# A change to a kernel

A Trainium2 kernel in raw Bass. Each change is traced through the code before it is run; then its result is given, and at the end why.

## The inputs

From the reference program:

~~~python
D_MODEL = 2048
BATCH = 1
SEQ = 256
DEPTH = 1
DEC_BATCH = 8
DEC_SEQ = 8
PAST_LEN = 2048
PAGE_SIZE = 128
SSM_WIDTH = 1024
SSM_GROUP_SIZE = 16
SSM_GROUPS = SSM_WIDTH // SSM_GROUP_SIZE
SSM_STATE = 64
DT_MIN = 0.001
DT_MAX = 0.1
HEAD_DIM = 128
HEADS_PER_GROUP = 4
WINDOWS = (128, 512, 2048)
DILATIONS = (1, 4, 16)
N_DIL_GROUPS = len(WINDOWS)
N_ATTN_HEADS = N_DIL_GROUPS * HEADS_PER_GROUP
QKV_WIDTH = N_ATTN_HEADS * HEAD_DIM
ATTN_OUT_WIDTH = HEADS_PER_GROUP * HEAD_DIM
ATTN_Q_BLOCK = 128
IN_SPLITS = (SSM_WIDTH, SSM_WIDTH + QKV_WIDTH, SSM_WIDTH + 2 * QKV_WIDTH,
             SSM_WIDTH + 3 * QKV_WIDTH, SSM_WIDTH + 3 * QKV_WIDTH + D_MODEL)
IN_WIDTH = SSM_WIDTH + 3 * QKV_WIDTH + 2 * D_MODEL
PEER_HEADS = 8
PEER_N_KEYS = 128
PEER_EXPERTS = PEER_N_KEYS ** 2
PEER_TOPK = 16
PEER_HALF_DIM = 128
PEER_QUERY_DIM = 2 * PEER_HALF_DIM
PEER_TOKEN_BLOCK = 128
DEEPNORM_ALPHA = (2.0 * DEPTH) ** 0.25
DEEPNORM_BETA = (8.0 * DEPTH) ** -0.25
LN_EPS = 1e-5
~~~

The reference program's inputs, by name, type and shape:

~~~text
x_prompt: float32 [1, 256, 2048]
x_sample: float32 [8, 8, 2048]
cache_kv_w128: float32 [8, 128, 2, 4, 128]
cache_kv_w512: float32 [8, 512, 2, 4, 128]
cache_kv_w2048: float32 [8, 2048, 2, 4, 128]
state_ssm: float32 [8, 64, 64, 2]
w_in: float32 [2048, 9728]
ssm_log_dt: float32 [64]
ssm_a_re: float32 [64, 64]
ssm_a_im: float32 [64, 64]
ssm_b_re: float32 [64, 64, 16]
ssm_b_im: float32 [64, 64, 16]
ssm_c_re: float32 [64, 16, 64]
ssm_c_im: float32 [64, 16, 64]
ssm_d: float32 [1024]
ssm_w_glu: float32 [1024, 1024]
w_branch_ssm: float32 [1024, 2048]
w_branch_attn: float32 [512, 2048]
w_out: float32 [2048, 2048]
ln1_g: float32 [2048]
ln1_b: float32 [2048]
peer_w_q: float32 [2048, 2048]
peer_sub_keys_1: float32 [128, 128]
peer_sub_keys_2: float32 [128, 128]
peer_u: float32 [16384, 2048]
peer_v: float32 [16384, 2048]
ln2_g: float32 [2048]
ln2_b: float32 [2048]
~~~

## The kernel

This version passes the check below. Parts that the changes do not touch are left out, as marked.

~~~python
from contextlib import ExitStack, contextmanager
import numpy as np
import concourse.bass as bass
from concourse import mybir
F32 = mybir.dt.float32
I32 = mybir.dt.int32
U32 = mybir.dt.uint32
ALU = mybir.AluOpType
ACT = mybir.ActivationFunctionType
AX = mybir.AxisListType
P = 128
D = 2048
KT = D // P
SEQ = 256
NB, NS = 8, 8
SAMPLE = NB * NS
T = SEQ + SAMPLE
PT = SEQ // P
HALF = D // 2
# ... lines 20 to 28 left out
QKV_TILES = 3 * NHEAD
CLASSES = (1, 4, NS)
CBLK = sum(CLASSES)
PAIRS = NJ // 2
LANES = 4
SPLIT = 5
CPARTS = ((0, 4), (4, 7), (7, 10), (10, CBLK))
CRING = len(CPARTS)
CSTEPS = NB // 2
CACHE_W = LANES * 4 * P
SUBS = 2 * len(CPARTS) * CSTEPS
FAR = 1.0e30
PH, PK, PTOP = 8, 128, 16
EXPERTS = PH * PTOP
HEADS = PT * PH
H_DVE = 3
H_ACT = KT - H_DVE
PAIRED = PH // 2
EA = PAIRED * PTOP
LAG = 2
AHEAD = 24
ROWS = HEADS * PTOP
DIAGS = 4
URING, VRING = 4, 8
VA = 4
ALPHA = 2.0 ** 0.25
EPS = 1e-5
NEG = -3.0e38
ROUND = 1.5 * 2.0 ** 23
TWO_PI_HI = 6.28125
TWO_PI_LO = 2.0 * float(np.pi) - TWO_PI_HI
PI_SAFE = 3.1415925
RING = 4
WSLOT = KT * P
PER_HEAD = 3 * NG
N_PRE = 8
N_SSM = N_PRE + 3 * QUADS
SSM_ORDER = [("u", 0)]
for _q in range(QUADS):
    SSM_ORDER += [("head", 2 * _q)] + ([("u", _q + 1)] if _q + 1 < QUADS else []) + [("head", 2 * _q + 1)]
SSM_AT = {t: n for n, t in enumerate(SSM_ORDER)}
assert N_PRE + len(SSM_ORDER) == N_SSM
FILL = 4
O_FILL = N_PRE + 2 * QUADS
N_X = QUADS + QKV_TILES
N_GLU = N_X + QUADS // 2
A_GS, A_GA, A_BS = 0, KT, 2 * KT
A_BA = A_BS + QUADS
A_OUT = A_BA + NJ
A_Q = A_OUT + KT
A_ALL = A_Q + KT
N_B = N_GLU + A_ALL
N_MERGE = N_B + 3 * KT
N_OUT = N_MERGE + KT
N_ALL = N_OUT + KT
assert N_GLU % RING == 0 and A_ALL % RING == 0
_R, _U = list(range(RING)), list(range(RING, 2 * RING))
HOME = (_U[:2] + _R) * 5 + _U[:2]
HOME += _U[2:] + _R + _U[:2] + _R
HOME += (_U + _R) * ((A_ALL - A_OUT) // (2 * RING))
assert len(HOME) == A_ALL and HOME[-RING:] == _R
BEFORE = [max((b for b in range(c) if HOME[b] == HOME[c]), default=None) for c in range(A_ALL)]
TURN = [HOME[:c].count(HOME[c]) + (N_GLU // RING if HOME[c] < RING else 0) + 1 for c in range(A_ALL)]
RING_USES = N_GLU // RING + HOME.count(0)
assert all(HOME.count(k) == HOME.count(0) for k in _R)
LAST_IN = [max(c for c in range(A_ALL) if HOME[c] == k) for k in range(2 * RING)]
SLOTS_B = 2 * KT
A_PRE = 6
QPARTS = KT // 2
A_DOTS = [4] * 4 + [3] * 12 + [2] * 3 + [0] * 13
A_ADDS = [0, 0, 0, 1] + [2] * 12 + [1] * 3 + [2, 1] * 5 + [1] + [1, 0]
N_ADDS = 2
U_HOMES, M_HOMES = [VRING + k for k in range(URING)], [VA, VA + 1]
V_HOME = list(range(VA)) * 11
V_HOME += U_HOMES + list(range(VA)) + U_HOMES[:3]
V_HOME += M_HOMES + U_HOMES[3:] + list(range(VA)) + U_HOMES[:2]
assert len(V_HOME) == EA
V_BEFORE = [max((b for b in range(e) if V_HOME[b] == V_HOME[e]), default=None) for e in range(EA)]
V_TURN = [V_HOME[:e].count(V_HOME[e]) + (EA // URING if V_HOME[e] >= VRING else 0) + 1 for e in range(EA)]
V_USES = [V_HOME.count(k) for k in range(VRING)]
# ... lines 109 to 115 stand in the diff
assert U_TO[-1] == EA and V_WIDE < V_TO[-1] + N_ADDS <= EA
assert min(i for i in range(SLOTS_B) if V_TO[i] > V_WIDE) > min(i for i in range(SLOTS_B) if U_TO[i] == EA)
LATE = 8
TOP_1, TOP_2 = 4, 16
HEAD_DOTTED = [next(i for i in range(SLOTS_B) if U_TO[i] >= (h + 1) * PTOP) for h in range(PAIRED)]
assert all(V_TO[i] <= PTOP * sum(d < i for d in HEAD_DOTTED) for i in range(SLOTS_B))
FILLS = N_X - N_SSM
HEAD_EVAC = [max(N_SSM, N_SSM - O_FILL + PER_HEAD * (j + 1)) for j in range(NJ)]
assert HEAD_EVAC[PAIRS - 1] == N_SSM and HEAD_EVAC[-1] == N_X
SLOTS = 12
assert FILLS == SLOTS
GATES_AT = {0: (0,), 1: (1,), 3: (2,), 5: (3,), 6: (4,), 7: (5,), 8: (6, 7)}
class Chain:
    def __init__(self, eng, sem):
        self.eng, self.sem, self.done, self.base, self.i, self.per = eng, sem, 0, 0, None, 0
    def link(self, ins):
        self.done += 1
        ins.then_inc(self.sem, 1)
        if self.i is None:
            self.eng.wait_ge(self.sem, self.done)
        else:
            self.eng.wait_ge(self.sem, self.i * self.per + self.done)
    @contextmanager
    def loop(self, steps, per):
        base = self.done
        with self.eng.Fori(0, steps) as i:
            self.i, self.per = i, per
            yield i
        assert self.done - base == per, (self.done - base, per)
        self.i, self.done = None, base + steps * per
class Region:
    def __init__(self, arena, lo, hi):
        self.arena, self.at, self.hi = arena, lo, hi
    def take(self, *shape):
        n = int(np.prod(shape))
        lo = self.at
        self.at += n + n % 2
        assert self.at <= self.hi, (self.at, self.hi, shape)
        v = self.arena[:, lo:lo + n]
        if len(shape) > 1:
            c = "abcd"[:len(shape)]
            v = v.rearrange(f"p ({' '.join(c)}) -> p {' '.join(c)}", **dict(zip(c[1:], shape[1:])))
        return v
def spread(ap, dim, n):
    shape = list(ap.shape)
    return ap.unsqueeze(dim).to_broadcast(shape[:dim] + [n] + shape[dim:])
def layer_kernel(nc, A, O):
    with ExitStack() as ctx:
        COLS = 53200
        arena = ctx.enter_context(nc.sbuf_tensor("arena", [P, COLS], F32))
        ps = ctx.enter_context(nc.psum_tensor("ps", [P, 8, 512], F32))
        def sem(name):
            return ctx.enter_context(nc.semaphore(name))
        r = Region(arena, 0, COLS)
        xT = r.take(KT, T)
        ring = r.take(RING, WSLOT)
        ident = r.take(P)
        lo_qkv = r.at
        qkv = r.take(QKV_TILES, T)
        lo_g = r.at
        gT = r.take(QUADS, T)
        lo_a = r.at
        r = Region(arena, lo_a, COLS)
        rot = r.take(2, STILES, SEQ)
        hi_rot = r.at
        mag = r.take(STILES)
        fre_z, fim_z = (r.take(STILES + PER_QUAD) for _ in range(2))
        fre, fim = fre_z[:, 0:STILES], fim_z[:, 0:STILES]
        h0m = r.take(STILES, 2, NB)
        rotx = r.take(2, 2, T)
        magx = r.take(2, T)
        mask = r.take(T)
        lo_m = r.at
        m1 = r.take(2, T)
        m2 = r.take(2, T)
        gw = r.take(2, T)
        hs = r.take(2, 2, T)
        hi_m = r.at
        uq = r.take(2, T)
        ypre = r.take(T)
        braw = r.take(2, P)
        craw = r.take(2, P)
        bbq = r.take(2, P)
        btq = r.take(2, P)
        ccq = r.take(2, P)
        dskip = r.take(QUADS)
        lo_fin = COLS - STILES * 2 * NFIN
        assert r.at <= lo_fin
        fin = Region(arena, lo_fin, COLS).take(STILES, 2, NFIN)
        r = Region(arena, lo_qkv + 8 * T, lo_g)
        half = r.take(2, STILES, SEQ // 2)
        r = Region(arena, lo_m, hi_m)
        s_h0 = r.take(STILES, 2, NB)
        s_dt, s_are, s_aim, s_x, s_n, s_r, s_u, s_sin, s_cos, s_br, s_bi, s_den, s_p, s_q = (
            r.take(STILES) for _ in range(14))
        r = Region(arena, lo_a, hi_rot)
        cache = r.take(CRING, CACHE_W)
        lo_qz = r.at
        qz0 = [r.take(NB * 40) for _ in range(2)]
        qz1 = [r.take(NB * 136) for _ in range(2)]
        qz2 = [r.take(SAMPLE * 33) for _ in range(2)]
        hi_qz = r.at
        pt0 = r.take(NG, P)
        pt1 = r.take(NG * PT, P)
        r = Region(arena, hi_rot, COLS)
        so = r.take(QUADS, T)
        dist = r.take(NG, SEQ)
        dist_c = r.take(NG, P)
        dist_n = r.take(NG, SAMPLE)
        slopes = r.take(NJ, NG)
        slopes_s = r.take(PAIRS, NG)
        vtok = r.take(PT, NG, P)
        vnew = r.take(NG, P)
        s0 = r.take(NG, P)
        sc = r.take(NG, P)
        sn = r.take(NG, SAMPLE)
        scn = arena[:, r.at - NG * (P + SAMPLE):r.at]
        st = r.take(3, 4)
        sig = r.take(2, T)
        s1 = r.take(NG, SEQ)
        ptc = r.take(NG, P)
        ptn = r.take(NG, SAMPLE)
        osamp = r.take(P)
        assert r.at <= lo_fin
        def at(lo, *shape):
            return Region(arena, lo, COLS).take(*shape)
        segs = [lo_qkv + (PER_HEAD * j + 1) * T for j in range(NJ)]
        ub = [at(lo, D) for lo in segs]
        diag = at(segs[0] + D, DIAGS, P)
        qh = at(segs[1] + D, 2, SEQ)
        r = Region(arena, segs[2] + D, segs[2] + 8 * T)
        k12 = r.take(2, PK)
        adiag = r.take(P)
        joined = r.take(P)
        r = Region(arena, segs[3] + D, segs[3] + 8 * T)
        pairs = r.take(SAMPLE)
        onesm = r.take(P)
        iota = r.take(PTOP)
        ln1 = r.take(2, KT)
        lo_v = lo_a
        lo_acc = lo_v + (VA - 1) * D
        lo_h = lo_acc + D
        lo_m = lo_h + D
        lo_gg = lo_m + 2 * D
        assert lo_gg + D == hi_rot
        vb = [at(lo_g, D)] + [at(lo_v + k * D, D) for k in range(VA - 1)] + [
            at(lo_m, D), at(lo_m + D, D), at(0, D), at(D, D)]
        acc_a, htok_a = at(lo_acc, D), at(lo_h, D)
        def v_home(e):
            return (vb + ub)[V_HOME[e]]
        def prompt_u_slot(n):
            return (U_FIRST + n) % URING
        r = Region(arena, lo_v, lo_acc)
        y_a, h_a = r.take(HALF), r.take(HALF)
        hT_a = r.take(KT, SAMPLE)
        q_a = r.take(HALF)
        qT_a = r.take(2 * PAIRED, P)
        x_a = r.take(HALF)
        r = Region(arena, lo_acc, lo_m)
        sig_a = r.take(2, HALF)
        prod_a = r.take(2, HALF)
        r = Region(arena, lo_m, lo_gg)
        m_a = r.take(HALF)
        mT_a = r.take(KT, SAMPLE)
        g1_a, b1_a = r.take(HALF), r.take(HALF)
        mT = at(lo_m, KT, SEQ)
        sq = mT
        yt, yt_a = at(2 * D, D), at(3 * D, HALF)
        g2, b2 = at(lo_acc, D), at(lo_h, D)
        r = Region(arena, (VRING - VA) * D, lo_qkv)
        ln2_rows, one_row = r.take(2 * D)[0:1], r.take(P)[0:1]
        r = Region(arena, lo_gg, hi_rot)
        gsg = r.take(2, 2, SEQ)
        gp = r.take(2, 2, SEQ)
        htok = [at(hi_rot, D), at(lo_gg, D)]
        lo_sx = hi_rot + QUADS * T
        sx = at(lo_sx, PT, 2 * PH, PK)
        sx_a = at(lo_sx, 2 * PAIRED, PK)
        rest = at(lo_sx, HALF)
        r = Region(arena, lo_sx + HALF, lo_sx + D)
        var, rv, rs, nt = (r.take(SEQ) for _ in range(4))
        r = Region(arena, lo_sx + PT * 2 * PH * PK, COLS)
        v16 = r.take(2, PTOP)
        i16 = r.take(2, PTOP)
        if16 = r.take(2, PTOP)
        t16 = r.take(PTOP)
        p16 = r.take(PTOP)
        ab = r.take(2, PTOP)
        abf = r.take(2, PTOP)
        e12 = r.take(2, PTOP)
        gsum = r.take(PAIRED)
        gsum_b, ginv = r.take(HEADS), r.take(1)
        oh = r.take(2, PTOP, PTOP)
        cand = r.take(PTOP, PTOP)
        sc2 = r.take(2, PK)
        eidx = r.take(PT, EXPERTS)
        gate = r.take(PT, EXPERTS)
        idxs = r.take(2, 2, 8)
        act_ = r.take(2 * PTOP)
        gel = r.take(HEADS, PTOP)
        wgt = r.take(PTOP)
        eidx_a, gate_a, act_a, gel_a, wgt_a = (r.take(EA) for _ in range(5))
        bns = r.take(4, 6)
        bna = r.take(2)
        bnx = r.take(2)
        lnr = r.take(4)
        wsem = [sem(f"weights_{k}") for k in range(RING)]
        csem = wsem + [sem(f"chunks_{k}") for k in range(RING)]
        chunk_at = [ring[:, k, :] for k in range(RING)] + ub
        first_stored = sem("first_heads_stored")
        used = sem("tile_multiplied")
        evac = sem("tile_evacuated")
        x_in = [sem(f"x_in_{c}") for c in range(4)]
        small_in = sem("ssm_small_in")
        dvc, poc = sem("dve_chain"), sem("pool_chain")
        su_dt, su_trig, su_rot, su_act = sem("dt"), sem("trig"), sem("tables"), sem("setup_act")
        su_arg = sem("trig_args")
        idx_ready = sem("expert_indices")
        b_in, c_in = sem("b_in"), sem("c_in")
        bb_ready, bt_done, bt_ready = sem("b_scaled"), sem("b_transposed"), sem("b_staged")
        cc_ready = sem("c_staged")
        bu_ready, bu_free = sem("bu_ready"), sem("bu_free")
        rotx_ready, magx_ready = sem("rotx_ready"), sem("magx_ready")
        h_ready, y_done, fin_done = sem("h_ready"), sem("y_done"), sem("final_copied")
        ypre_ready, g_ready = sem("ypre_ready"), sem("gelu_ready")
        stored = sem("outputs_stored")
        sig_ready, so_ready, glu_done = sem("glu_sigmoid"), sem("s5_out"), sem("glu_multiplied")
        att_in = sem("attention_constants")
        cache_in = [sem(f"cache_in_{k}") for k in range(CRING)]
        cache_used = sem("cache_used")
        qz_zero, qs_ready, qz_ready = sem("qz_zero"), sem("qs"), sem("qz")
        vt_done, vt_ready = sem("v_transposed"), sem("v_token_major")
        sc0_done, sc1_done = sem("scores_0"), sem("scores_1")
        mx, ex = sem("softmax_max"), sem("softmax_exp")
        p_ready = sem("probabilities")
        pt_done, pt_ready = sem("p_transposed"), sem("p_staged")
        o_done, o_ready = sem("attended"), sem("attention_out")
        os_ready = sem("sample_attention_staged")
        sg_ready, merged = sem("gates_sigmoid"), sem("merged")
        ln_in = sem("ln1_in")
        resid, mean_done, cent, sq_ready, var_done = (
            sem("residual"), sem("mean"), sem("centred"), sem("squared"), sem("variance"))
        rv_ready, rs_ready, nrm, h_done = sem("rv"), sem("rsqrt"), sem("normed"), sem("h_feature")
        h_rest = sem("h_last_features")
        qh_ready, psc_done, sx_ready = sem("query_staged"), sem("subkey_scores"), sem("scores_out")
        a_in, a_sig, a_m = sem("sample_in"), sem("sample_gates"), sem("sample_merged")
        a_t, a_tr, a_h, packed = (
            sem("sample_transposed"), sem("sample_staged"), sem("sample_h"), sem("sample_h_packed"))
        a_q, a_sxd, a_sx = sem("sample_queries"), sem("sample_subkeys"), sem("sample_scores")
        stat_in, stat_done = sem("half_statistics"), sem("statistics_joined")
        a_sq, a_rt = sem("sample_variance"), sem("sample_rsqrt")
        a_idx, a_gelu, a_summed = sem("sample_indices"), sem("sample_gelu"), sem("sample_summed")
        ua_used, va_used, a_f, ya_ready = (
            sem("sample_u_used"), sem("sample_v_used"), sem("sample_f"), sem("sample_y"))
        ht_done, ht_ready = sem("h_transposed"), sem("h_token_major")
        peer_in = sem("peer_small_in")
        gd_ready, ge_ready = sem("gate_diff"), sem("gate_exp")
        usem = [sem(f"u_rows_{k}") for k in range(URING)]
        vsem = [sem(f"v_rows_{k}") for k in range(VRING)]
# ... lines 375 to 386 left out
        def _(sp):
# ... lines 388 to 402 left out
            for n in range(RING, N_PRE):
                sp.wait_ge(used, n - RING + 1)
# ... lines 405 to 410 left out
            for m, (kind, x) in enumerate(SSM_ORDER):
                sp.wait_ge(used, N_PRE + m - RING + 1)
# ... lines 413 to 422 left out
            for n in range(N_SSM, N_SSM + RING - 1):
                sp.wait_ge(used, n - RING + 1)
# ... lines 425 to 433 left out
            for n in range(N_SSM + RING - 1, N_GLU):
                sp.wait_ge(used, n - RING + 1)
# ... lines 436 to 441 left out
            def chunks(lo, hi):
                for c in range(lo, hi):
                    k = HOME[c]
                    if BEFORE[c] is not None:
                        sp.wait_ge(used, N_GLU + BEFORE[c] + 1)
                    elif k < RING:
                        sp.wait_ge(used, N_GLU - RING + k + 1)
# ... lines 449 to 455 left out
            def stream(lo, hi):
                assert (hi - lo) % RING == 0 and lo % RING == 0
                with sp.Fori(0, (hi - lo) // RING) as i:
                    for k in range(RING):
                        sp.wait_ge(used, i * RING + (lo - RING + k + 1))
# ... lines 461 to 473 left out
            for hh in range(2):
                for c in range(2):
                    sp.dma_start(htok_a[hh * SAMPLE:(hh + 1) * SAMPLE, c * HALF:(c + 1) * HALF],
                                 h_a[c * SAMPLE:(c + 1) * SAMPLE, :]).then_inc(packed, 16)
            chunks(A_Q + 2 * RING, A_ALL)
            for n in range(N_B, N_MERGE):
                sp.wait_ge(used, n - RING + 1)
# ... lines 481 to 485 left out
            stream(N_OUT + RING, N_ALL)
            sp.wait_ge(used, N_ALL)
            sp.dma_start(ln2_rows, A["ln2"]).then_inc(l2_in, 16)
            sp.wait_ge(ya_ready, 1)
            for c in range(2):
                sp.dma_start(O["y"][SEQ:T, c * HALF:(c + 1) * HALF],
                             yt_a[c * SAMPLE:(c + 1) * SAMPLE, :]).then_inc(y_out, 16)
            for a in range(PT):
                for c in range(2):
                    sp.wait_ge(y_ready, 2 * a + c + 1)
                    sp.dma_start(O["y"][a * P:(a + 1) * P, c * HALF:(c + 1) * HALF],
                                 yt[:, c * HALF:(c + 1) * HALF]).then_inc(y_out, 16)
            sp.wait_ge(y_out, (2 + 2 * PT) * 16)
        @block.tensor
        def _(pe):
            for s, n in ((y_done, 2), (psc_done, 2), (v_used2, VRING), (bt_done, 1), (bu_ready, 1)):
# ... lines 502 to 506 left out
            for n in range(N_PRE):
# ... lines 508 to 515 left out
                ins.then_inc(used, 1)
            def tile(kind, x, parts=(0, 1)):
# ... lines 518 to 525 left out
                if 1 in parts:
                    ins.then_inc(used, 1)
# ... lines 528 to 572 left out
            def heads_tile(f, parts=(0, 1)):
# ... lines 574 to 579 left out
                if 1 in parts:
                    ins.then_inc(used, 1)
            def gate_tile(m):
# ... lines 583 to 591 left out
                matmuls(ps[:, 7, 0:T], lambda t: s[:, t, :], lambda t: gT[:, t, :],
                        QUADS).then_inc(used if m % 2 else glu_done, 1)
# ... lines 594 to 599 left out
            def values_transposed(p, hh):
# ... lines 601 to 606 left out
                for a in range(PT):
# ... lines 608 to 632 left out
            def window(lane, b, g, c):
                hh, half = lane // 2, lane % 2
                z, wide, at = ((qz0, 160, 32 * b), (qz1, 544, 128 * b + 32 * c), (qz2, 1056, 32 * (NS * b + c)))[g]
                return z[hh][:, half * wide + at:half * wide + at + 32]
            def cached(p, n, lo):
# ... lines 638 to 641 left out
                for blk in range(c0, c1):
                    g = 0 if blk == 0 else 1 if blk < SPLIT else 2
                    c = blk - (0, 1, SPLIT)[g]
                    at = lo + (g * P if lo == 0 else 0)
                    for lane in range(LANES):
                        ins = pe.matmul(ps[32 * lane:32 * lane + 32, 6, at:at + P], window(lane, b, g, c),
# ... lines 648 to 656 left out
            def probabilities_transposed(p, hh):
# ... lines 658 to 663 left out
                for g in range(NG):
                    for a in range(PT):
                        t = g * PT + a
# ... lines 667 to 669 left out
            def attended(p, hh):
# ... lines 671 to 675 left out
                for t in range(NG * PT):
                    ins = pe.matmul(ps[:, 0, P:SEQ], vtok[:, t % PT, t // PT, :], pt1[:, t, :],
                                    start=False, stop=(t == NG * PT - 1), skip_group_check=True)
# ... lines 679 to 697 left out
            def halves(bank, lhs, chunk, first):
                for b in range(2):
                    for c in range(2):
                        ins = pe.matmul(ps[c * SAMPLE:(c + 1) * SAMPLE, bank + b, :], lhs,
                                        chunk[:, c * HALF + b * 512:c * HALF + (b + 1) * 512],
                                        start=first, stop=True, skip_group_check=True)
                return ins
            def sample_product(n, steps, bank, lhs, first=0):
                for t in range(first, steps):
                    k = HOME[n + t]
                    pe.wait_ge(csem[k], 16 * TURN[n + t])
                    halves(bank, lhs(t), chunk_at[k], t == 0).then_inc(used, 1)
# ... lines 710 to 773 left out
            def query_chunk(t):
                b, k = t // QPARTS, HOME[A_Q + t]
                pe.wait_ge(csem[k], 16 * TURN[A_Q + t])
                for kk in range(2):
                    row = 2 * (t % QPARTS) + kk
                    for c in range(2):
                        at = (2 * kk + c) * 512
                        ins = pe.matmul(ps[c * SAMPLE:(c + 1) * SAMPLE, 6 + b, :], hT_a[:, row, :],
                                        chunk_at[k][:, at:at + 512], start=(row == 0), stop=True, skip_group_check=True)
                ins.then_inc(used, 1)
# ... lines 784 to 804 left out
            def merge_tile(i, k):
                p = 4 * (k % 2)
                def at(t):
                    n = 3 * k + t
                    pe.wait_ge(wsem[n % RING], i * (3 * 16) + 16 * (RING_USES + n // RING + 1))
                    return slot(n % RING)
                s = at(0)
                pe.wait_ge(merged, i * 4 + (k + 1))
                matmuls(ps[:, p, 0:SEQ], lambda t: s[:, t, :], lambda t: xT[:, t, 0:SEQ], KT).then_inc(used, 1)
                s = at(1)
                matmuls(ps[:, p + 1, 0:SEQ], lambda t: s[:, t, :], lambda t: xT[:, t, 0:SEQ], KT).then_inc(used, 1)
                s = at(2)
                matmuls(ps[:, p + 2, 0:SEQ], lambda t: s[:, t, :], lambda t: so[:, t, 0:SEQ], QUADS)
                matmuls(ps[:, p + 3, 0:SEQ], lambda t: s[:, QUADS + t, :], lambda t: qkv[:, PER_HEAD * t, 0:SEQ],
                        NJ).then_inc(used, 1)
# ... lines 820 to 828 left out
            for t in range(KT):
# ... lines 830 to 832 left out
                matmuls(ps[:, k, 0:SEQ], lambda u: slot(k)[:, u, :], lambda u: mT[:, u, :], KT).then_inc(used, 1)
# ... lines 834 to 843 left out
            def h_turned(q):
                for a in range(PT):
                    n = PT * q + a
# ... lines 847 to 851 left out
                    ins.then_inc(ht_done, 1)
# ... lines 853 to 857 left out
            def subkey_scores(i, k):
# ... lines 859 to 861 left out
                for a in range(PT):
                    ins = pe.matmul(ps[:, 2 + p, a * PK:(a + 1) * PK], qh[:, p, a * P:(a + 1) * P],
                                    k12[:, p, :], start=(a == 0), stop=(a == PT - 1), skip_group_check=True)
                ins.then_inc(psc_done, 1)
            def query_tile(k):
                pe.wait_ge(wsem[k % RING], 16 * (RING_USES + (N_OUT - N_B + k) // RING + 1))
                pe.wait_ge(qh_ready, k + 1)
                matmuls(ps[:, k % 2, 0:SEQ], lambda t: slot(k % RING)[:, t, :], lambda t: xT[:, t, 0:SEQ],
                        KT).then_inc(used, 1)
# ... lines 871 to 879 left out
            pe.wait_ge(ht_ready, 4 * PT)
# ... lines 881 to 883 left out
            for a in range(PT):
# ... lines 885 to 893 left out
                if a == 0:
                    pe.wait_ge(l2_in, 16)
                    pe.wait_ge(one_set, 1)
                    for q in range(8):
                        if q >= 2:
                            pe.wait_ge(l2_ready, q - 1)
                        pe.matmul(ps[:, 6 + q % 2, :], one_row, ln2_rows[:, q * 512:(q + 1) * 512],
                                  start=True, stop=True).then_inc(l2_spread, 1)
                def head(h, first, blocks):
                    for e in range(PTOP):
                        n = first + e
                        v = e % VRING
                        pe.wait_ge(vsem[v], h * (16 * PTOP // VRING) + (16 * (n // VRING + 1) + 16 * V_USES[v]))
# ... lines 907 to 919 left out
                else:
# ... lines 921 to 924 left out
                    pe.wait_ge(quarter_used, VRING + LAG * PTOP)
# ... lines 926 to 930 left out
        def _(act):
# ... lines 932 to 942 left out
            for n in range(N_PRE):
                act.wait_ge(used, n + 1)
# ... lines 945 to 955 left out
            def stage_u(q):
                act.wait_ge(used, N_PRE + SSM_AT["u", q] + 1)
                act.wait_ge(ypre_ready, q)
                evacuate(uq[:, q % 2], SSM_AT["u", q] % 2)
            def stage_head(x):
                m = SSM_AT["head", x]
                act.wait_ge(used, N_PRE + m + 1)
# ... lines 963 to 986 left out
            def heads_tile(f):
                act.wait_ge(used, N_SSM + f + 1)
                evacuate(qkv[:, O_FILL + f, :], 7)
            def gate_tile(m):
                if m % 2 == 0:
                    act.wait_ge(glu_done, m // 2 + 1)
                else:
                    act.wait_ge(used, N_X + m // 2 + 1)
# ... lines 995 to 1007 left out
            def stage_values(p, hh):
# ... lines 1009 to 1011 left out
                act.activation(vtok.rearrange("p a g d -> p a (g d)"), ps[:, 0:PT, 0:NG * P], ACT.Copy)
# ... lines 1013 to 1064 left out
            for g in range(2):
                act.wait_ge(used, N_GLU + (A_GA, A_BS)[g])
# ... lines 1067 to 1081 left out
            for b in range(2):
                act.wait_ge(used, N_GLU + A_Q + (b + 1) * QPARTS)
# ... lines 1084 to 1094 left out
            for i in range(KT):
                act.wait_ge(used, N_B + 3 * i + 2)
# ... lines 1097 to 1117 left out
            def stage_h(q):
                for a in range(PT):
                    n = PT * q + a
                    act.wait_ge(ht_done, n + 1)
# ... lines 1122 to 1124 left out
            for k in range(KT):
                p = k % 2
                act.wait_ge(used, N_OUT + k + 1)
# ... lines 1128 to 1130 left out
                act.activation(sx[:, :, k, :],
                               ps[:, 2 + p, 0:PT * PK].rearrange("p (a k) -> p a k", a=PT), ACT.Copy).then_inc(sx_ready, 1)
# ... lines 1133 to 1136 left out
            def head_gelu(h):
# ... lines 1138 to 1140 left out
                act.wait_ge(u_used, (h + 1) * PTOP + URING)
# ... lines 1142 to 1160 left out
        def _(pool):
# ... lines 1162 to 1197 left out
                    src = A[f"cache_{k}"][m // CRING]
                    pool.dma_start(cache[:, k, 0:src.shape[1]], src).then_inc(cache_in[k], 16)
            pool.wait_ge(fin_done, STILES + 2)
            caches(0, 0, 2)
            pool.wait_ge(att_in, 5 * 16)
            caches(0, 2, CRING)
            pool.wait_ge(qz_zero, 1)
            for p in range(PAIRS):
                for hh in range(2):
                    j = 2 * p + hh
                    pool.wait_ge(qs_ready, j + 1)
                    if p:
                        pool.wait_ge(cache_used, p * SUBS)
                    ins = spread_sample(hh, *(qkv[:, j * PER_HEAD + g, SEQ:T] for g in range(NG)))
                ins.then_inc(qz_ready, 1)
                caches(p, CRING, SUBS // 2 + CRING)
                pool.wait_ge(pt_ready, 5 * p + 5)
                for hh in range(2):
                    ins = spread_sample(hh, *(ptc[:, g, hh * SAMPLE:(hh + 1) * SAMPLE] for g in range(NG)))
                ins.then_inc(qz_ready, 1)
                caches(p, SUBS // 2 + CRING, SUBS)
                if p + 1 < PAIRS:
                    caches(p + 1, 0, CRING)
            def v_landed(e):
                return (vsem + usem)[V_HOME[e]]
            def sample_rows(table, e, buf, sem_):
                off = bass.IndirectOffsetOnAxis(eidx_a[:, e:e + 1].bitcast(I32), 0)
                pool.indirect_dma_start(buf, None, A[table], off).then_inc(sem_, 16)
            def sample_u(e):
                pool.wait_ge(a_idx, e // PTOP + 1)
                if e >= URING:
                    pool.wait_ge(ua_used, e - URING + 1)
                sample_rows("peer_u", e, ub[e % URING], usem[e % URING])
            def sample_v(e):
                if e == 0:
                    pool.wait_ge(a_sx, 2)
                if V_BEFORE[e] is not None:
                    pool.wait_ge(va_used, V_BEFORE[e] + 1)
                elif V_HOME[e] >= VRING:
                    pool.wait_ge(ua_used, EA)
                elif V_HOME[e] >= VA:
                    pool.wait_ge(var_done, 1)
                sample_rows("peer_v", e, v_home(e), v_landed(e))
            pool.wait_ge(first_stored, PAIRS * 16)
            pool.wait_ge(stored, (NJ - PAIRS + 1) * 16)
            for k in range(URING):
                pool.wait_ge(used, N_GLU + LAST_IN[RING + k] + 1)
            for e in range(A_PRE + URING):
                sample_u(e)
            for e in range(VA):
                sample_v(e)
            for i in range(SLOTS_B):
                for e in range(max(A_PRE + URING, U_FROM[i]), U_TO[i]):
                    sample_u(e)
                for e in range(max(VA, V_FROM[i]), V_TO[i]):
                    sample_v(e)
            columns = eidx.rearrange("p a e -> p (a e)")
            def prompt_rows(table, n, buf, sem_):
                off = bass.IndirectOffsetOnAxis(columns[:, n:n + 1].bitcast(I32), 0)
                pool.indirect_dma_start(buf, None, A[table], off).then_inc(sem_, 16)
            def u_row(n):
                if n % PTOP == 0:
                    pool.wait_ge(idx_ready, n // PTOP + 1)
                pool.wait_ge(u_used, n + 1)
                k = prompt_u_slot(n)
                prompt_rows("peer_u", n, ub[k], usem[k])
            def v_row(n):
                pool.wait_ge(v_used2, n + 1)
                last = n - (HEADS - LAG) * PTOP
                if last >= VRING:
                    pool.wait_ge(quarter_used, last + 1)
                prompt_rows("peer_v", n, vb[n % VRING], vsem[n % VRING])
            for e in range(V_TO[-1], EA):
                sample_v(e)
            for n in range(URING - U_FIRST):
                pool.wait_ge(va_used, V_LAST[VRING + prompt_u_slot(n)] + 1)
                u_row(n)
            for n in range(VA):
                pool.wait_ge(va_used, V_LAST[n] + 1)
                v_row(n)
# ... lines 1278 to 1294 stand in the diff
                if n >= VRING:
                    v_row(n)
        @block.vector
        def _(dve):
            for s, n in ((bu_free, 2), (h_ready, 2), (merged, 2), (resid, RING), (u_used, URING),
                         (ypre_ready, 1), (dg_ready, 1)):
                dve.sem_inc(s, n)
            chain = Chain(dve, dvc)
            link = chain.link
            TT, TS, STT = dve.tensor_tensor, dve.tensor_scalar, dve.scalar_tensor_tensor
            dve.wait_ge(su_dt, 1)
            TT(s_u, s_are, s_dt, ALU.mult).then_inc(su_arg, 1)
            link(TT(s_x, s_aim, s_dt, ALU.mult))
            link(TS(s_n, s_x, 1.0 / (2.0 * float(np.pi)), ROUND, ALU.mult, ALU.add))
            link(TS(s_n, s_n, -ROUND, None, ALU.add))
            link(STT(s_r, s_n, -TWO_PI_HI, s_x, ALU.mult, ALU.add))
            link(STT(s_r, s_n, -TWO_PI_LO, s_r, ALU.mult, ALU.add))
            link(TS(s_r, s_r, PI_SAFE, -PI_SAFE, ALU.min, ALU.max))
            link(STT(s_p, s_r, -1.0, s_r, ALU.mult, ALU.max))
            TS(s_p, s_p, -1.0, float(np.pi) / 2, ALU.mult, ALU.add).then_inc(su_arg, 1)
            dve.memset(fre_z[:, STILES:], 0.0)
            dve.memset(fim_z[:, STILES:], 0.0)
            link(TT(s_den, s_are, s_are, ALU.mult))
            link(TT(s_q, s_aim, s_aim, ALU.mult))
            link(TT(s_den, s_den, s_q, ALU.add))
            link(dve.reciprocal(s_den, s_den))
            dve.wait_ge(su_act, 1)
            link(TT(h0m.rearrange("p s c b -> p s (c b)"), s_h0.rearrange("p s c b -> p s (c b)"),
                    spread(mag, 2, 2 * NB), ALU.mult))
            dve.wait_ge(su_trig, 1)
            TT(s_br, mag, s_cos, ALU.mult)
            link(TT(s_bi, mag, s_sin, ALU.mult))
            link(TS(s_br, s_br, -1.0, None, ALU.add))
            TT(fre, s_br, s_are, ALU.mult)
            TT(fim, s_bi, s_are, ALU.mult)
            TT(s_q, s_bi, s_aim, ALU.mult)
            link(TT(s_n, s_br, s_aim, ALU.mult))
            TT(fre, fre, s_q, ALU.add)
            link(TT(fim, fim, s_n, ALU.subtract))
            TT(fre, fre, s_den, ALU.mult)
            link(TT(fim, fim, s_den, ALU.mult))
            dve.tensor_copy(rot[:, 0, :, 0], s_cos)
            link(dve.tensor_copy(rot[:, 1, :, 0], s_sin))
            n = 1
            while n < SEQ:
                c, s = rot[:, 0, :, 0:n], rot[:, 1, :, 0:n]
                cn = rot[:, 0, :, n - 1:n].to_broadcast([P, STILES, n])
                sn_ = rot[:, 1, :, n - 1:n].to_broadcast([P, STILES, n])
                a_, b_ = half[:, 0, :, 0:n], half[:, 1, :, 0:n]
                TT(a_, c, cn, ALU.mult)
                link(TT(b_, s, sn_, ALU.mult))
                link(TT(rot[:, 0, :, n:2 * n], a_, b_, ALU.subtract))
                TT(a_, c, sn_, ALU.mult)
                link(TT(b_, s, cn, ALU.mult))
                link(TT(rot[:, 1, :, n:2 * n], a_, b_, ALU.add))
                n *= 2
            dve.sem_inc(su_rot, 1)
            def states(i, j):
                p = j % 2
                s = i * PER_QUAD + j
                bu = ps[:, 2 + 2 * p:4 + 2 * p, 0:T]
                cos, sin = spread(rotx[:, p, 0, :], 1, 2), spread(rotx[:, p, 1, :], 1, 2)
                dve.wait_ge(bu_ready, i * PER_QUAD + (j + 2))
                dve.wait_ge(rotx_ready, i * PER_QUAD + (j + 1))
                dve.wait_ge(h_ready, i * PER_QUAD + (j + 2))
                TT(m1, bu, cos, ALU.mult)
                TT(m2, bu, sin, ALU.mult).then_inc(bu_free, 1)
                dve.wait_ge(bu_free, i * PER_QUAD + (j + 3))
                TT(gw[:, 0, :], m1[:, 0, :], m2[:, 1, :], ALU.add)
                link(TT(gw[:, 1, :], m1[:, 1, :], m2[:, 0, :], ALU.subtract))
                starts = gw[:, :, SEQ:T:NS]
                link(TT(starts, starts, h0m[:, s], ALU.add))
                dve.wait_ge(magx_ready, i * PER_QUAD + (j + 1))
                for c in range(2):
                    ins = dve.tensor_tensor_scan(m1[:, c, :], magx[:, p, :], gw[:, c, :], 0.0, ALU.mult, ALU.add)
                link(ins)
                TT(m2, m1, cos, ALU.mult)
                link(TT(gw, m1, sin, ALU.mult))
                dve.wait_ge(y_done, i * PER_QUAD + (j + 1))
                dve.wait_ge(fin_done, i * PER_QUAD + (j + 1))
# ... lines 1375 to 1405 left out
            dve.memset(arena[:, lo_qz:hi_qz], 0.0).then_inc(qz_zero, 1)
# ... lines 1407 to 1493 left out
            dve.wait_ge(used, N_GLU + A_OUT)
# ... lines 1495 to 1498 left out
            dve.wait_ge(used, N_GLU + A_Q)
# ... lines 1500 to 1555 left out
            def sample_dot(e):
                k = e % URING
                if e == 0:
                    dve.wait_ge(packed, 4 * 16)
                dve.wait_ge(usem[k], 16 * (e // URING + 1))
# ... lines 1561 to 1589 left out
            for i in range(KT):
                p = i % 2
                dve.wait_ge(sg_ready, i + 1)
                dve.wait_ge(used, N_B + 3 * i + 3)
# ... lines 1594 to 1596 left out
            for i in range(KT):
                dve.wait_ge(used, N_MERGE + i + 1)
# ... lines 1599 to 1622 left out
            def dot(n):
# ... lines 1624 to 1626 left out
                dve.wait_ge(usem[k], 16 * ((EA + n) // URING + V_HOME.count(VRING + k) + 1))
# ... lines 1628 to 1636 left out
            def diagonal(n):
                dve.wait_ge(v_used2, n + 1 + VRING - DIAGS)
                e = n % PTOP
                TS(diag[:, n % DIAGS, :], ident, wgt[:, e:e + 1], None, ALU.mult).then_inc(dg_ready, 1)
            def add_quarter(n):
                v, e = n % VRING, n % PTOP
                dve.wait_ge(vsem[v], 16 * (n // VRING + 1 + V_USES[v]))
                dve.wait_ge(quarter_used, n - (HEADS - LAG) * PTOP + VRING)
                lo = 512 if n < ROWS - PTOP else 0
                STT(rest[:, lo:], vb[v][:, HALF + lo:], wgt[:, e:e + 1], rest[:, lo:], ALU.mult,
# ... lines 1647 to 1655 left out
            dve.wait_ge(ht_ready, 4 * PT)
# ... lines 1657 to 1660 left out
            for n in range(TOP_1, TOP_2):
# ... lines 1662 to 1664 left out
            for n in range(TOP_2, AHEAD):
                dot(n)
            dve.wait_ge(sx_ready, KT + 2)
            dve.memset(one_row, 1.0).then_inc(one_set, 1)
            def second_norm(a):
                f = ps[:, 4 * a:4 * a + 4, :]
                dve.wait_ge(v_used2, VRING + EXPERTS * (a + 1))
# ... lines 1672 to 1680 left out
                y4, g4 = (v.rearrange("p (q n) -> p q n", q=4) for v in (yt, g2))
# ... lines 1682 to 1684 left out
                for c in range(2):
                    one = slice(c * HALF, (c + 1) * HALF)
                    STT(yt[:, one], yt[:, one], lnr[:, 1:2], b2[:, one], ALU.mult, ALU.add).then_inc(y_ready, 1)
            sample_f = ps[:, 4:6, :]
            for h in range(HEADS):
# ... lines 1690 to 1692 left out
                if h == HEADS - LAG:
                    dve.wait_ge(idx_ready, HEADS)
                    dve.memset(rest, 0.0).then_inc(quarter_used, VRING)
                if h > HEADS - LAG:
                    dve.wait_ge(quarter_used, (h - (HEADS - LAG)) * PTOP + VRING)
                weights(h)
                for e in range(PTOP):
# ... lines 1700 to 1707 left out
                    if h == PH - 1 and e == 4:
                        dve.wait_ge(l2_ready, 8)
                        half_norm(2, sample_f, [(slice(c * SAMPLE, (c + 1) * SAMPLE), *(
                            v[:, c * HALF:(c + 1) * HALF] for v in (g2, b2))) for c in range(2)],
                            6, yt_a).then_inc(ya_ready, 1)
# ... lines 1713 to 1719 left out
def constants():
# ... lines 1721 to 1740 left out
    return {
        "ident": np.eye(P, dtype=f), "ones": np.full((P, P), 1.0 / D, f), "mask": mask.astype(f),
# ... lines 1743 to 1748 left out
def lay_out(x):
    tok = np.concatenate([x["x_prompt"].reshape(SEQ, D), x["x_sample"].reshape(SAMPLE, D)])
# ... lines 1751 to 1766 left out
    rows = (x["w_in"][:, lo:lo + D], x["w_in"][:, lo + D:], x["w_branch_ssm"], x["w_branch_attn"], x["w_out"], w_q)
# ... lines 1768 to 1794 left out
    def half_rows(a):
        return a.reshape(-1, 2, HALF).transpose(1, 0, 2).reshape(-1, HALF)
    out["x_halves"] = half_rows(x["x_sample"].reshape(SAMPLE, D))
# ... lines 1798 to 1803 left out
OUTS = {"y": (T, D), "kv": (P, 2 * NHEAD, T), "ssm": (P, STILES, 2, NFIN)}
def kernel(**inputs):
# ... lines 1806 to 1818 left out
    return (y[:SEQ][None], y[SEQ:].reshape(NB, NS, D), *prompt, ssm[:1], *sample, ssm[1:])
~~~

## The check

Each version is built for the chip and then run in the instruction-level simulator with its race detector on. The run must end, and the outputs must be finite and agree with the reference within bounds. A version can fail by a data race, a semaphore race, a deadlock, NaN or inf, wrong values, a read of memory that it has not written, or a refusal by the build. The simulator fills memory that was never written with NaN and refuses most reads of bytes that still belong to an earlier tile. The race detector takes semaphore waits and drains, with what follows from them, as order. Queue order serves between TensorE's matmuls and transposes, except in the row-tile case below; on another engine it does not order a compute instruction's write after an earlier compute instruction's read, whatever the distance. It also counts as data races, when nothing orders them, two engines on one PSUM bank and 32-partition quadrant, reads included; two matmuls from different row tiles of one tiling mode into one bank and quadrant; and two Pool instructions in which different Q7 cores both read or both write the same 16 partitions, the cores being counted from each operand's start partition. A wait on an engine's compute instruction covers its earlier compute instructions. Most reads of SBUF or PSUM bytes last written under another tensor's name are refused, padding included.

## Change 1, to the kernel above

~~~diff
--- before.py
+++ after.py
@@ -109,7 +109,7 @@
 V_LAST = [max((e for e in range(EA) if V_HOME[e] == k), default=None) for k in range(VRING + URING)]
 U_FIRST = 2
 V_WIDE = V_HOME.index(VRING)
-V_EARLY = VA + 2
+V_RING = VA + 2
 U_TO = [A_PRE + sum(A_DOTS[:i + 1]) for i in range(SLOTS_B)]
 V_TO = [sum(A_ADDS[:i + 1]) for i in range(SLOTS_B)]
 U_FROM, V_FROM = [A_PRE] + U_TO[:-1], [0] + V_TO[:-1]
@@ -1278,17 +1278,19 @@
             for n in range(URING - U_FIRST, URING):
                 pool.wait_ge(va_used, V_LAST[VRING + prompt_u_slot(n)] + 1)
                 u_row(n)
-            for n in range(URING, TOP_2 + URING):
+            for n in range(URING, TOP_2):
                 u_row(n)
-            for n in range(VA, V_EARLY):
+            for n in range(VA, V_RING):
                 pool.wait_ge(va_used, V_LAST[n] + 1)
+                v_row(n)
+            for n in range(TOP_2, TOP_2 + URING):
+                u_row(n)
+            for n in range(V_RING, VRING):
+                pool.wait_ge(used, N_ALL - RING + n - V_RING + 1)
                 v_row(n)
             for n in range(TOP_2 + URING, AHEAD):
                 u_row(n)
-            pool.wait_ge(used, N_ALL)
             pool.wait_ge(ht_done, 4 * PT)
-            for n in range(V_EARLY, VRING):
-                v_row(n)
             for n in range(ROWS):
                 if n + AHEAD < ROWS:
                     u_row(n + AHEAD)
~~~

### Trace

1. The diff in order:
 - Constants: `V_EARLY` becomes `V_RING`, same value VA + 2 = 6.
 - Pool, after `u_row(2), u_row(3)`: the loop `range(URING, TOP_2 + URING)` (n = 4..19) is split into 4..15 and 16..19, with v_row(4), v_row(5) between. This touches `vb[4]`, `vb[5]`, `vsem[4..5]`, `va_used`.
 - v_row(6), v_row(7) move before u_row(20..23), behind `pool.wait_ge(used, N_ALL - RING + n - V_RING + 1)`. This touches `vb[6]`, `vb[7]`, `vsem[6..7]`.
 - `pool.wait_ge(used, N_ALL)` goes. `pool.wait_ge(ht_done, 4 * PT)` stays, now after those two rows.

2. Renamed constant: the printed uses are the two loops and the new wait, all 6. No shape changes, and each gather keeps its form. Row order per `vsem` is unchanged: one row each for v = 4..7 before the main loop. Closed.

3. Can v_row(4) and v_row(5) block Pool earlier than before? They wait for `V_LAST[n] + 1`. `V_HOME` has 44 + 11 entries before `M_HOMES`, so homes 4 and 5 are last used by e = 55 and 56, giving waits of 56 and 57. Earlier, u_row(2) and u_row(3) use slots (2+2)%4 = 0 and (2+3)%4 = 1, homes 8 and 9, last used at e = 62 and 63, so Pool has already waited for `va_used` 63 and 64. The waits are already met. `v_used2 >= 5, 6` is met by the initial VRING = 8 in `(v_used2, VRING)`. No new deadlock.

4. Are `vb[4]`, `vb[5]` free at that time? They lie at lo_m and lo_m + D, which is `mT` (KT * SEQ = 4096 columns), read by the output product and by `sq` for the statistics. Before them u_row(15) waits `u_used >= 16`; with initial URING = 4 that needs twelve dots, through dot(11). The loop `range(TOP_1, TOP_2)` follows `dve.wait_ge(ht_ready, 4 * PT)`. ht_ready stands on PE's `ht_done`, from transposes of the normalised h, which come after the `mT` products. Closed by that DVE wait.

5. What lies under `vb[6]`, `vb[7]`? The list gives `at(0, D), at(D, D)`: columns 0..2047 and 2048..4095. The arena starts with `xT = r.take(KT, T)`, 16 * 320 = 5120 columns, 0..5119; `ring` starts at 5120. So `vb[6]` covers xT tiles 0..5 and part of 6, and `vb[7]` the rest of 6 through most of 12. Neither is a ring slot.

6. Which reads of xT remain? `query_tile(k)` reads `xT[:, t, 0:SEQ]` for every t in 0..15 and increments `used` to N_OUT + k + 1; N_ALL = N_OUT + 16. New waits: n = 6 gives N_ALL - 4 + 0 + 1 = N_ALL - 3, so k = 12 is done and k = 13, 14, 15 may still read. n = 7 gives N_ALL - 2, leaving k = 14, 15. Those are the last-use counts of ring slots 0 and 1, but the bytes are xT's, whose last reader finishes at N_ALL.

7. Does something else order the gathers after query 15? u_row(19) precedes v_row(6) and waits `u_used >= 20`, hence dot(15), hence `ht_ready` at 8 and all the `h_turned` transposes. This covers the transposes' reads of h despite the later `ht_done` wait. It covers query 15 only if the last transpose, or its staging, follows that query. The PE and ACT lines placing `h_turned` and `stage_h` among the queries are left out.

8. Printed evidence on this: DVE waits `sx_ready, KT + 2` only after dots through 23, just before `dve.memset(one_row, 1.0)`. `one_row` is at columns 12288..12415, in ring slot 3 (11264..13311), read by query 15. That placement fits dots overlapping the last queries. Indices for heads 0 and 1, through `idx_ready` 2, need not depend on the last query. No printed wait before v_row(6) reaches `used` N_ALL.

9. DMA and PE share no queue; the Trainium skill's DMA page makes a completion semaphore the only ordering of data movement. A gather into columns 0..2047 can therefore overwrite what query 13 still streams.

10. Remaining places: u_row(16..23) keep `idx_ready` and `u_used` waits. PE's query tiles wait on nothing from the moved rows. The main loop's v_row(8) onward cycles to `vb[0]` after `v_used2`. No further fault.

11. Forecast: the first fault is an unordered write of `vb[6]`, then `vb[7]`, against the TensorE reads of xT by the last query tiles, found by the race detector ahead of any wrong values. The remaining doubt is step 7: an unseen transpose after the last query would close it through `ht_ready`.

Verdict before the run: it fails with a data race (chance of passing: 14 in 100).

### Result

The version failed with a data race.

~~~text
RaceCondition: Single-core race (core 0)
WRITE(arena) without proper synchronization with prior op READ(arena) which is PE instruction #3550, but this WRITE is only synchronized with PE instructions through #3511. The current op is SDMA packets on SWDGE queue 0 (qPoolDynamic) engines 0,1,2,3,4,5,6,7,8,9,10,11,12,13,14,15 (#218 on engine 0).
Prior Instruction I-4192 :  PE Matmult wait:S[query_staged]>=16 out=[dt.float32@ps_set+512:[[4096, 128], [1, 256]]] in=[dt.float32@arena_set:[[53200, 128], [1, 256]], dt.float32@arena_set+11264:[[53200, 128], [1, 128]]] start_tensor_calc=True stop_tensor_calc=False tile_size=(128, 128) tile_position=(0, 0) 
Current Instruction I-6537 :  PL DMACopy out=[dt.float32@arena_set:[[53200, 128], [1, 2048]]] in=[dt.float32@in_peer_v_set:[[2048, 16384], [1, 2048]], dt.int32@arena_set+51836:[[53200, 128], [1, 1]], R[Pool_last_index_6535]] queue=qPoolDynamic mode=Copy oob_is_err=True cce_op=AluOpType.bypass single_packet=False ant_dge_precooked=False  update:S[v_rows_6]+=16
~~~

## Trying a fix

Step 6 found it: I-6537 is v_row(6), writing xT columns 0..2047, and I-4192 is query 15's first matmul (`query_staged` 16, slot 3 at 11264). Count N_ALL - 3 is the faulty line; both rows need N_ALL, still ahead of u_row(20).

~~~diff
--- before.py
+++ after.py
@@ -1286,6 +1286,6 @@
             for n in range(TOP_2, TOP_2 + URING):
                 u_row(n)
+            pool.wait_ge(used, N_ALL)
             for n in range(V_RING, VRING):
-                pool.wait_ge(used, N_ALL - RING + n - V_RING + 1)
                 v_row(n)
             for n in range(TOP_2 + URING, AHEAD):
~~~

N_ALL comes with query 15's last matmul, so both gathers follow every query read of xT. The `h_turned` reads are ordered through dot(15), which follows `ht_ready` 8 and precedes u_row(19). The new risk is deadlock, as u_row(20) now waits for query 15; the printed query waits need weights and `qh_ready`, not dots 20 to 23. Left-out ACT order is the remaining doubt, and it looks small. Chance of passing: 90 in 100.

The patched version passed the check.

The pass confirms the cure: `vb[6]` and `vb[7]` are now written only after the last query's reads. No smaller count of `used` would fit, since that query reads every tile of `xT` and raises `used` only at its end. Given up are the staggered waits and any overlap of these two gathers with the last queries; `u_row(20)` to `u_row(23)` now also wait for query 15. That `ht_ready` covers the transposes rests on left-out lines. The patched version was not run on a chip.

## Why change 1 failed

The check's rule decides: only semaphore waits and drains, with what follows from them, order a gather's write after a TensorE read. Before the change, `pool.wait_ge(used, N_ALL)` protected these bytes.

A chip would be exposed too: nothing holds the gather until the reads end, so the last queries could read expert rows. Whether timing makes that visible there was not run.

The trace in hindsight. Step 6 decided it, with step 5 supplying the addresses. Recounted, the values of these two steps hold. Step 9 puts its rule too broadly: a completion semaphore orders what follows a DMA, and within one ring a later write also comes after an earlier read. Here the gather comes second, so what must order it is Pool's wait on `used` before it issues the gather.

Step 7 left one doubt, that `ht_ready` through `u_row(19)` might cover query 15, because the lines placing `h_turned` are left out. The message settles it: the write is ordered only through an earlier PE instruction.

Step 4's order of the transposes after the `mT` products also rested on left-out lines. The patched version keeps `v_row(4)` and `v_row(5)` at the same place and passes.

Step 8's reading of the `one_row` placement was an inference; the result bears out its conclusion.

To carry over. When a single wait for the last user is split into per-slot counts, work out the destination's arena columns and find the last reader of those bytes; a count that frees a weight-ring slot does not free a tensor that every remaining tile reads.
